# A change to a kernel

A Trainium2 kernel in raw Bass. Each change is traced through the code before it is run; then its result is given, and at the end why.

## The inputs

From the reference program:

~~~python
D_MODEL = 1024
BATCH = 1
SEQ = 512
DEPTH = 2
DN_HEADS = 8
DN_HEAD_DIM = 128
DN_WIDTH = DN_HEADS * DN_HEAD_DIM
DN_CONV = 5
DN_CHUNK = 64
SW_HEADS = 16
SW_KV_HEADS = 4
SW_HEAD_DIM = 64
SW_WINDOW = 128
SW_BLOCK = 128
ROPE_THETA = 10000.0
FFN_HIDDEN = ((8 * D_MODEL // 3 + 255) // 256) * 256
DN_ALPHA = (2.0 * DEPTH) ** 0.25
DN_BETA = (8.0 * DEPTH) ** -0.25
LN_EPS = 1e-5
RMS_EPS = 1e-6
COL_SIZES = (
    3 * DN_WIDTH,
    DN_WIDTH,
    2 * DN_HEADS,
    2 * DN_HEADS,
    SW_HEADS * SW_HEAD_DIM,
    SW_KV_HEADS * SW_HEAD_DIM,
    SW_KV_HEADS * SW_HEAD_DIM,
    2 * D_MODEL,
)
IN_COLS = sum(COL_SIZES)
kernel_name = "hybrid_deltanet_swa_deepnorm_encoder"
_drawn_inputs = setup_inputs
def setup_inputs(seed: int = 0) -> dict:
    key = jax.random.key(seed)
    ks = jax.random.split(key, 20)
    f32 = jnp.float32
    nrm = lambda k, shape, scale: jax.random.normal(k, shape, f32) * scale
    x = jax.random.normal(ks[0], (BATCH, SEQ, D_MODEL), f32)
    w_in = nrm(ks[1], (DEPTH, D_MODEL, IN_COLS), D_MODEL ** -0.5)
    conv_w = nrm(ks[2], (DEPTH, DN_CONV, 3 * DN_WIDTH), DN_CONV ** -0.5)
    a_log = jnp.log(jax.random.uniform(ks[3], (DEPTH, 2, DN_HEADS), f32, 1.0, 16.0))
    dt = jnp.exp(jax.random.uniform(ks[4], (DEPTH, 2, DN_HEADS), f32,
                                    math.log(1e-3), math.log(1e-1)))
    dt_bias = dt + jnp.log(-jnp.expm1(-dt))
    dn_norm_w = 1.0 + nrm(ks[5], (DEPTH, DN_HEAD_DIM), 0.02)
    sinks = nrm(ks[6], (DEPTH, SW_HEADS), 0.5)
    w_branch_a = nrm(ks[7], (DEPTH, DN_WIDTH, D_MODEL), DN_WIDTH ** -0.5)
    w_branch_b = nrm(ks[8], (DEPTH, SW_HEADS * SW_HEAD_DIM, D_MODEL),
                     (SW_HEADS * SW_HEAD_DIM) ** -0.5)
    w_out = nrm(ks[9], (DEPTH, D_MODEL, D_MODEL), D_MODEL ** -0.5 * DN_BETA)
    ln1_g = 1.0 + nrm(ks[10], (DEPTH, D_MODEL), 0.02)
    ln1_b = nrm(ks[11], (DEPTH, D_MODEL), 0.02)
    w_gate_up = nrm(ks[12], (DEPTH, D_MODEL, 2 * FFN_HIDDEN), D_MODEL ** -0.5)
    w_down = nrm(ks[13], (DEPTH, FFN_HIDDEN, D_MODEL), FFN_HIDDEN ** -0.5 * DN_BETA)
    ln2_g = 1.0 + nrm(ks[14], (DEPTH, D_MODEL), 0.02)
    ln2_b = nrm(ks[15], (DEPTH, D_MODEL), 0.02)
    return {"x": x, "w_in": w_in, "conv_w": conv_w, "a_log": a_log,
            "dt_bias": dt_bias, "dn_norm_w": dn_norm_w, "sinks": sinks,
            "w_branch_a": w_branch_a, "w_branch_b": w_branch_b, "w_out": w_out,
            "ln1_g": ln1_g, "ln1_b": ln1_b, "w_gate_up": w_gate_up,
            "w_down": w_down, "ln2_g": ln2_g, "ln2_b": ln2_b}
def setup_inputs(seed=0):
    import zlib
    import numpy as np
    out = dict(_drawn_inputs(seed))
    spreads = {}
    factors = {'dn_norm_w': 8.0, 'sinks': 8.0}
    for name, (base, spread) in spreads.items():
        noise = np.random.default_rng([zlib.crc32(name.encode()), seed]).standard_normal(out[name].shape)
        drawn = base * np.exp(spread * noise) if base else spread * noise
        out[name] = jnp.asarray(drawn.astype(out[name].dtype))
    for name, factor in factors.items():
        out[name] = (out[name] * factor).astype(out[name].dtype)
    return out
~~~

## The kernel

This version passes the check below. Parts that the changes do not touch are left out, as marked.

~~~python
from contextlib import ExitStack
import numpy as np
import concourse.bass as bass
from concourse import mybir
F32 = mybir.dt.float32
F32R = mybir.dt.float32r
BF16 = mybir.dt.bfloat16
F16 = mybir.dt.float16
I32 = mybir.dt.int32
ALU = mybir.AluOpType
ACT = mybir.ActivationFunctionType
AX_X = mybir.AxisListType.X
P = 128
SEQ = 512
D = 1024
DEPTH = 2
CHUNKS = SEQ // P
KT = D // P
# ... lines 19 to 21 left out
GROUPS = 4
HD = 64
GQ = 4
# ... lines 25 to 27 left out
ALPHA = (2.0 * DEPTH) ** 0.25
LN_EPS = 1e-5
RMS_EPS = 1e-6
ATT_SCALE = HD ** -0.5
NEG_BIG = 1.0e30
E_SCALE = 1024.0
# ... lines 34 to 51 left out
C_ID = 0
C_TRIF = P
C_TRIB = 2 * P
C_ALL = 3 * P
SIDE = [("k", 0), ("k", 1)] + [("q", n) for n in range(KT)] + [("v", 0), ("v", 1)]
ROPED = 2 + KT
FILL = []
# ... lines 59 to 69 stand in the diff
SHARE = dict(zip(SPOTS, (2, 1, 2, 1, 2, 1, 1, 2, 2, 2, 1, 1, 3, 1, 1, 3)))
SHARE_LAST = dict(zip(SPOTS, (2, 2, 2, 2, 2, 2, 2, 2, 3, 2, 2, 2, 3, 0, 0, 0)))
def share(h, spot):
    return (SHARE_LAST if h == HEADS - 1 else SHARE)[spot]
ISSUED = {}
_n = sum(AHEAD)
for _h in range(HEADS):
# ... lines 77 to 79 left out
T_G, T_NEG_CUM, T_EG, T_NEG_EG, T_BETA, T_NEG_BETA = range(6)
SMALL = 8
def trunk(nc, x_in, stream, w_ba, conv_w, a_log, dt_bias, dn_norm, sinks, ln_rows, ln_cols, consts, masks, trig_in, out):
    with ExitStack() as ctx:
        base = [nc.sbuf_base + (-nc.sbuf_base) % 64]
        def place(name, shape, dt, at=None):
            size = int(np.prod(shape[1:])) * (2 if dt in (BF16, F16) else 4)
            if at is None:
                at = base[0]
                base[0] += size + (-size) % 32
            return nc.alloc_sbuf_tensor_at(name, shape, dt, offset=at)
        def sem(name):
            return ctx.enter_context(nc.semaphore(name))
        PS = ctx.enter_context(nc.psum_tensor("PS", [P, 8, 512], F32))
# ... lines 94 to 107 left out
        mx, mn, es, den, rd = (place(f"att_{n}", [P, GQ], F32) for n in range(5))
        id_bf = place("id_bf", [P, P], BF16)
        id_16 = place("id_16", [P, P], F16)
        minus_two = place("minus_two", [P, P], F16)
        neg_bf = [place(f"neg_bf{r}", [P, P], BF16) for r in range(2)]
        cw = place("cw", [P, DEPTH * U_QKV, CONV], F32)
        dn_w = place("dn_w", [P, DEPTH], F32)
        ln_c = place("ln_c", [P, DEPTH * 2, 2, KT], F32)
# ... lines 116 to 121 stand in the diff
        ln_st = place("ln_st", [P, CHUNKS, 12], F32)
        ln_mv = place("ln_mv", [P, CHUNKS, 2], F32)
        ln_rs = place("ln_rs", [P, CHUNKS, 1], F32)
        ln_nm = place("ln_nm", [P, CHUNKS, 1], F32)
        big = base[0]
        KB = 1024
# ... lines 128 to 151 left out
        for r in range(2):
            at = work[0]
            NAl.append(head_buf(f"NAl{r}", blk, F16))
            V.append(head_buf(f"V{r}", blk, F16))
            NAT.append(place(f"NAT{r}", blk, F32, at))
            at = work[0]
            X.append(head_buf(f"X{r}", blk, F16))
            Y.append(head_buf(f"Y{r}", blk, F16))
            TMP.append(place(f"TMP{r}", blk, F32, at))
        S = [[head_buf(f"S{r}{odd}", [P, P]) for odd in range(2)] for r in range(2)]
# ... lines 162 to 174 left out
        kz = place("kz", [P, GROUPS, SEQ], F32, big + 112 * KB)
        pr = place("pr", [P, GQ, 3, P], F32, big + 96 * KB)
        pT = place("pT", [P, 3, 512], F32, big + 102 * KB)
        o_g = place("o_g", [P, CHUNKS, GQ * HD], F32, big + 108 * KB)
# ... lines 179 to 207 left out
        def released(l, p):
            return l * ((len(ORDER) + 1 - p % 2) // 2) + p // 2
# ... lines 210 to 212 left out
        def new_blocks(lev, upper):
            size = 1 << lev
            pairs = [(slice(at, at + size), slice(at + size, at + 2 * size)) for at in range(0, P, 2 * size)]
# ... lines 216 to 220 left out
        unit_done = sem("unit_done")
        w_hi_done = sem("w_hi_done")
        gate_pre = sem("gate_pre")
        ready_bf = sem("ready_bf")
# ... lines 225 to 280 left out
        fill_free = [sem(f"fill_free{p}") for p in range(2)]
# ... lines 282 to 295 left out
        z_silu = sem("z_silu")
# ... lines 297 to 301 left out
        stats_step = sem("stats_step")
        probs = sem("probs")
        den_step = sem("den_step")
        qs_mm = [sem(f"qs_mm{r}") for r in range(2)]
        sink_exp = sem("sink_exp")
        p_turned = sem("p_turned")
# ... lines 308 to 341 left out
        def _(sp):
            for c in range(CHUNKS // 2):
                sp.dma_start(x[:, c, :], x_in[:, c, :]).then_inc(x_loaded[c], 16)
            for l in range(0, DEPTH):
# ... lines 346 to 355 left out
            sp.wait_ge(x_affine, (DEPTH * 2 - 1) * 8 + 2)
            sp.dma_start(out[:, 2, :], x[:, 2, :]).then_inc(stored, 16)
            for half in range(2):
                sp.wait_ge(x_affine, (DEPTH * 2 - 1) * 8 + 5 + half)
# ... lines 360 to 363 left out
        def _(pool):
            for l in range(0, DEPTH):
                def rotate(j):
# ... lines 367 to 374 left out
                    if kind == "q":
                        TT(qx[:, n, :], qx[:, n, :], turned, ALU.add).then_inc(rope_done, 1)
                    else:
                        for half in range(2):
                            part = slice(half * HD, (half + 1) * HD)
                            TT(kz[part, n * 2 + half, :], qx[part, n, :], turned[part], ALU.add).then_inc(rope_done, 1)
                            pool.wait_ge(rope_done, l * (ROPED + 2) + j * 2 + half + 1)
                def split_ba():
# ... lines 383 to 387 left out
                    nc.gpsimd.tensor_tensor(parts[2], parts[0], parts[1].bitcast(F32), ALU.subtract).then_inc(ba_split, 1)
                for u in range(l * UNITS, (l + 1) * UNITS):
# ... lines 390 to 395 left out
                    for n, w in enumerate(parts):
# ... lines 397 to 399 left out
                        nc.gpsimd.tensor_tensor(wl[s][:, w], w_raw[s][:, w], wh[s][:, w].bitcast(F32),
                                                ALU.subtract).then_inc(split_done, 1)
                    f = u % UNITS - U_QKV - SLOTS
                    if 0 <= f < U_FILL and FILL[f][0] in "qk":
                        rotate(SIDE.index(FILL[f]))
                    f = u % UNITS - U_QKV - U_FILL - 2
                    if 0 <= f < KT // 2:
                        for i in (2 * f, 2 * f + 1):
                            pool.wait_ge(oz_hi, l * KT + i + 1)
                            nc.gpsimd.tensor_tensor(ozl[:, i, :], flat(raw[:, i, :, :]), ozh[:, i, :].bitcast(F32),
                                                    ALU.subtract).then_inc(oz_lo, 1)
            pool.wait_ge(ln_loaded, DEPTH * 64)
            for c in (0, 1):
                pool.wait_ge(x_norm, (DEPTH * 2 - 1) * 4 + c + 1)
                nc.gpsimd.tensor_tensor(x[:, c, :], x[:, c, :], ln_g[:], ALU.mult).then_inc(x_affine_pool, 1)
                pool.wait_ge(x_affine_pool, c * 2 + 1)
                nc.gpsimd.tensor_tensor(x[:, c, :], x[:, c, :], ln_b[:], ALU.add).then_inc(x_affine_pool, 1)
        @block.tensor
        def _(pe):
# ... lines 419 to 507 left out
            for l in range(0, DEPTH):
                def qkv_unit(i, s):
                    pe.wait_ge(conv_step, (l * U_QKV + i * 2 + s - 1) * (CONV - 1))
                    feature_unit(unit_ready(l * PAIRS + AT_QKV + i, s), s, xh, xl)
                def qkv_turn(i, s):
                    pe.wait_ge(conv_silu, l * U_QKV + i * 2 + s + 1)
                    for c in range(CHUNKS):
                        ins = nc.tensor.transpose(PS[:, 2 + s, c * P:(c + 1) * P],
# ... lines 516 to 522 stand in the diff
                                  k == 0, k == KT - 1)
                ins.then_inc(ba_mm, 1)
                def decay_inputs():
                    pe.wait_ge(baT_ready, l + 1)
                    settle(pe)
                    for c in range(CHUNKS):
                        ins = nc.tensor.transpose(PS[:, 5, c * 32:(c + 1) * 32], baT[:, c * P:(c + 1) * P],
# ... lines 530 to 538 left out
                def fill(count):
                    for p, k in STEPS[filled[0]:filled[0] + count]:
                        kind, n, f = ORDER[p]
                        bank = fill_bank(p)
                        if k == 0:
                            pe.wait_ge(fill_free[p % 2], released(l, p))
# ... lines 545 to 549 left out
                        elif kind == "t":
                            j = SIDE.index(("v", n))
# ... lines 552 to 556 left out
                        else:
                            pair, odd = divmod(AT_FILL * 2 + f, 2)
# ... lines 559 to 613 left out
                def head(h, s, more):
                    n = l * HEADS + h
                    for lev in range(1, 7):
                        for r in range(2):
                            if lev == 1:
                                pe.wait_ge(na_hi, n * 2 + r + 1)
                            pe.wait_ge(y_upd[r], n * 7 + lev)
# ... lines 621 to 624 left out
                        fill(share(h, f"L{lev}"))
                        for r in range(2):
                            if lev == 1 and r == 1:
                                pe.wait_ge(na_lo, n * 2 + 2)
                            pe.wait_ge(v_ready[r], n * 6 + lev)
                            pe.wait_ge(x_upd[r], n * 7 + lev)
# ... lines 631 to 634 left out
                            alone = lev in BLOCK_LEVELS
# ... lines 636 to 729 left out
                def score(n):
                    g, b = divmod(n, CHUNKS)
                    lo, hi = max(b - 1, 0), min(b + 2, CHUNKS)
                    for j in range(hi - lo):
                        masked = lo + j != b
                        for q in range(GQ):
                            ins = mm(PS[:, j, q * P:(q + 1) * P], qx[:, g // 2 * GQ + q, b * P:(b + 1) * P],
                                     kz[:, g, (lo + j) * P:(lo + j + 1) * P], start=q == 0, stop=not masked,
                                     skip_group_check=True)
                        if masked:
                            mask = neg_bf[0 if lo + j < b else 1]
                            ins = mm(PS[:, j, :].rearrange("p (q t) -> p q t", q=GQ), id_bf[:], rows(mask[:]),
                                     start=False, stop=True, skip_group_check=True)
                    ins.then_inc(scores, 1)
                def block_unit(n, first):
                    pair, odd = divmod(AT_ATT * 2 + n, 2)
# ... lines 746 to 761 left out
                for n in range(GROUPS * CHUNKS):
                    g, b = divmod(n, CHUNKS)
                    m = l * GROUPS * CHUNKS + n
                    lo, hi = max(b - 1, 0), min(b + 2, CHUNKS)
                    pe.wait_ge(probs, m * 4 + 4)
                    settle(pe)
                    if b > 0 and n < GROUPS * CHUNKS - 1:
                        score(n + 1)
                    if n == 0:
                        for p in range(2):
                            pe.wait_ge(fill_free[p], released(l + 1, p))
                    for j in range(hi - lo):
                        for q in range(GQ):
                            ins = nc.tensor.transpose(PS[:, 4 + j, q * P:(q + 1) * P], pr[:, q, j, :], ident)
                    ins.then_inc(p_turned, 1)
# ... lines 777 to 786 left out
                    for q in range(GQ):
# ... lines 788 to 816 left out
                if l < DEPTH - 1:
                    turn_normed(l, 1)
        @block.scalar
        def _(act):
            A = nc.scalar.activation
# ... lines 822 to 827 left out
            def store_normed(l, n):
                m = l * 2 + n
                def scaled(k):
# ... lines 831 to 833 left out
                    A(xf[k % 3][:], PS[:, k, :], ACT.Identity, bias=offset, scale=gain).then_inc(xf_act, 1)
# ... lines 835 to 850 left out
            for dst, src in ((cw[:], conv_w), (exp_a[:], a_log.partition_broadcast(P)),
                             (dtb[:], dt_bias.partition_broadcast(P)), (cst[:, P:], consts[:, P:]),
                             (lev_mask[:], masks),
                             (dn_w[:], dn_norm), (snk[:], sinks.partition_broadcast(P))):
# ... lines 855 to 860 left out
            A(exp_a[:], exp_a[:], ACT.Exp).then_inc(ready_bf, 1)
            for l in range(0, DEPTH):
# ... lines 863 to 868 left out
                def fill_out(upto):
                    for p in range(acted[0], upto):
                        kind, n, f = ORDER[p]
                        src = PS[:, fill_bank(p), :]
                        if f is not None:
                            unit_full(l * PAIRS + AT_FILL + f // 2, f % 2)
                        if kind in "zg":
                            nc.scalar.copy(flat(raw[:, n + (HEADS if kind == "g" else 0), :, :]),
                                           src).then_inc(fill_free[p % 2], 1)
                        elif kind == "t":
                            act.wait_ge(v_turned, l * 2 + n + 1)
                            act.wait_ge(rope_done, roped(l, ROPED - 1))
                            act.wait_ge(v_stored, l * 2 + n)
                            nc.scalar.copy(v_tok[:, :, n * P:(n + 1) * P],
                                           src.rearrange("p (c t) -> p c t", c=CHUNKS)).then_inc(v_stored, 1)
                            act.wait_ge(v_stored, l * 2 + n + 1)
                            act.sem_inc(fill_free[p % 2], 1)
                        elif kind in "qkv":
                            j = SIDE.index((kind, n))
                            straight, turned = side_tiles(j)
                            if j >= 2:
                                act.wait_ge(rope_done, roped(l, min(j, ROPED + 1) - 2))
                            elif l > 0:
                                act.wait_ge(x_parked, l * CHUNKS * 16)
                            nc.scalar.copy(straight, src).then_inc(side_raw, 1)
                            act.wait_ge(side_raw, l * len(SIDE) + j + 1)
                            if kind == "v":
                                act.sem_inc(fill_free[p % 2], 1)
                                continue
                            for a in range(4):
                                to, of = (slice(32 * q, 32 * q + 32) for q in (a, a ^ 1))
                                act.dma_start(turned[to], straight[of]).then_inc(side_shift[j % 2], 16)
                    acted[0] = max(acted[0], upto)
                def head_out(i):
# ... lines 903 to 908 stand in the diff
                    act.wait_ge(ba_mm, l * 2 + 1)
                    A(baT[:], PS[0:32, 4, :], ACT.Copy).then_inc(baT_ready, 1)
                def decay_curves():
                    act.wait_ge(gate_dve, l * 19 + 4)
                    A(sm[3][:], sm[2][:], ACT.Exp).then_inc(gate_act, 1)
                def decay_logs():
                    act.wait_ge(gate_dve, l * 19 + 5)
                    A(sm[5][:], sm[4][:], ACT.Ln).then_inc(gate_act, 1)
                    A(sm[9][:], ba[:, :, 0:16], ACT.Sigmoid).then_inc(gate_act, 1)
                def decay_exponents():
                    act.wait_ge(gate_dve, l * 19 + 13)
                    A(tab[:, :, T_EG].rearrange("p h r c -> p h (r c)"),
                      tab[:, :, T_NEG_CUM].rearrange("p h r c -> p h (r c)"), ACT.Exp,
                      scale=-1.0).then_inc(gate_act, 1)
                def key_norms():
                    act.wait_ge(gate_dve, l * 19 + 17)
                    A(rn[:], rn[:], ACT.Sqrt).then_inc(gate_act, 1)
                def conv_centre(i, s):
                    unit_full(l * PAIRS + AT_QKV + i, s)
                    w = cw[:, bass.ds(l * U_QKV + i * 2 + s, 1), MID:MID + 1].rearrange("p a b -> p (a b)")
                    A(conv_acc[s][:], PS[:, s, :], ACT.Copy, scale=w).then_inc(conv_centred, 1)
                def conv_activate(i, s):
                    act.wait_ge(conv_step, (l * U_QKV + i * 2 + s + 1) * (CONV - 1))
                    A(conv_act[s][:], conv_acc[s][:], ACT.Silu).then_inc(conv_silu, 1)
                def keep_tokens(i, s, squares):
                    act.wait_ge(tok_ready, l * U_QKV + i * 2 + s + 1)
                    if squares:
                        act.wait_ge(tok_stored, l * U_QKV + i * 2 + s + 1)
                        for c in range(CHUNKS):
                            A(sq[:, c, :], PS[:, 2 + s, c * P:(c + 1) * P], ACT.Square,
                              accum_out=rn[:, bass.ds(i * 2 + s, 1), c].rearrange("p a -> p a"))
# ... lines 940 to 946 left out
                def front_decays(m, t):
                    for r in range(2):
                        edge = P - 1 if r == 0 else 0
                        act.wait_ge(g_rows, m * 2 + r + 1)
                        A(egl[t][r][:], PS[:, 4 + r, :].rearrange("p (c t) -> p c t", c=CHUNKS)[:, :, edge], ACT.Exp)
                        for c in range(CHUNKS):
                            ins = A(DT[r][:, c, :], PS[:, 4 + r, c * P:(c + 1) * P], ACT.Exp,
                                    bias=ht[t][:, T_NEG_CUM, r, c:c + 1])
# ... lines 955 to 984 left out
                def head(h, s, more):
                    n = l * HEADS + h
                    for lev in range(1, 7):
                        for r in range(2):
                            act.wait_ge(vx_mm[r], n * 6 + lev)
                            if lev in BLOCK_LEVELS:
                                new = PS[:, 3 * r + 2, :].rearrange("p (c t) -> p c t", c=CHUNKS)
                                for a, b in new_blocks(lev, r == 1):
# ... lines 993 to 995 left out
                                copy(X[r][:].rearrange("p c t -> p (c t)"), PS[:, 3 * r + 2, :]).then_inc(x_upd[r], 1)
                        if lev % 2 == 0:
                            fill_out(ISSUED[h, f"L{lev}"])
                        if not more and lev == 1:
                            act.wait_ge(rno_dve, l * 4 + 1)
                            A(rno[:, 0:HEADS - 1, :], rno[:, 0:HEADS - 1, :], ACT.Sqrt).then_inc(rno_act, 1)
# ... lines 1002 to 1007 stand in the diff
                          scale=E_SCALE).then_inc(e_ready[r], 1)
                    if more:
                        front_turned(n + 1, 1 - s)
# ... lines 1011 to 1016 stand in the diff
                            c = chunk[r]
                            act.wait_ge(tr_mm[r], n * 4 + step + 1)
                            if step == 0:
                                act.wait_ge(bdl_done, n * 2 + r + 1)
                            A(VN[r][:], PS[:, r, 2 * P:3 * P], ACT.Copy,
                              scale=ht[s][:, T_BETA, r, c:c + 1]).then_inc(vn_ready[r], 1)
                            if step < CHUNKS - 1:
                                A(VS[r][:], PS[:, r, 2 * P:3 * P], ACT.Copy,
                                  scale=bdl[s][r][:, c:c + 1]).then_inc(vs_ready[r], 1)
                        if step in (1, 2) and not more:
                            fill_out(ISSUED[h, f"S{step - 1}"])
                        if step > 0:
                            for r in range(2):
                                c = chunk[r]
                                act.wait_ge(qs_mm[r], n * 3 + step)
                                A(O1[r][:], PS[:, 2 + r, 0:P], ACT.Copy,
                                  scale=ht[s][:, T_EG, r, c:c + 1]).then_inc(o1_ready[r], 1)
                        if step == 1:
                            if more:
                                front_decays(n + 1, 1 - s)
                            fill_out(ISSUED[h, "S0"])
                            if not more:
                                head_out(6)
                        if step == 2:
                            fill_out(ISSUED[h, "S1"])
                    fill_out(ISSUED[h, "S2"])
                    if more:
                        front_high(n + 1)
                        fill_out(ISSUED[h, "P2"])
                    act.wait_ge(o_sum, (n + 1) * 4)
                    for c in range(CHUNKS):
                        ins = A(raw[:, bass.ds(h + 2 * HEADS, 1), c, :].rearrange("p a t -> p (a t)"),
                                o_dn[:, bass.ds(h, 1), c, :].rearrange("p a t -> p (a t)"), ACT.Square,
                                accum_out=rno[:, bass.ds(h, 1), c].rearrange("p a -> p a"))
                    ins.then_inc(o_ss, 1)
                for i in range(0, HEADS // 2 - 1):
                    head(i * 2, 0, True)
                    head(i * 2 + 1, 1, True)
                head(HEADS - 2, 0, True)
# ... lines 1056 to 1064 stand in the diff
                        act.wait_ge(osw_t, l * KT + g * 2 + t + 1)
                        copy(swh[:, g * 2 + t, :], PS[:, bank, :]).then_inc(osw_hi, 1)
# ... lines 1067 to 1082 stand in the diff
                        unit_full(l * PAIRS + AT_ATT + (n - 1) // 2, (n - 1) % 2)
                        copy(gate_b[:, n - 1, :], PS[:, 3, :]).then_inc(att_free, 1)
                    if n < KT // 2:
                        for i in (2 * n, 2 * n + 1):
                            act.wait_ge(oz_ready, l * KT + i + 1)
                            copy(ozh[:, i, :], flat(raw[:, i, :, :])).then_inc(oz_hi, 1)
                    act.wait_ge(p_turned, m + 1)
                    copy(pT[:, 0, :], PS[:, 4, :]).then_inc(pT_act, 1)
                    if n == KT - 1:
                        for j in range(KT):
                            A(gate_a[:, j, :], gate_a[:, j, :], ACT.Sigmoid).then_inc(gate_sig, 1)
                group_out(GROUPS - 1)
                act.wait_ge(scores, (l + 1) * GROUPS * CHUNKS)
                for c in range(CHUNKS):
                    act.dma_start(x[:, c, :], (x_in if l == 0 else x_park)[:, c, :]).then_inc(x_back, 16)
                for j in range(KT):
                    A(gate_b[:, j, :], gate_b[:, j, :], ACT.Sigmoid).then_inc(gate_sig, 1)
                act.wait_ge(o_scaled, (l + 1) * GROUPS * CHUNKS)
                if l < DEPTH - 1:
                    act.wait_ge(pv_mm, (l + 1) * GROUPS * CHUNKS)
# ... lines 1103 to 1113 left out
                def normed(n):
                    m = l * 2 + n
                    for c in range(CHUNKS):
                        act.wait_ge(ln_var, m * 4 + c + 1)
                        A(ln_rs[:, c, :], ln_rs[:, c, :], ACT.Sqrt).then_inc(ln_sqrt, 1)
                        act.wait_ge(ln_factor, m * 8 + c * 2 + 2)
                        w = slice(0, D if c < CHUNKS - 1 else D // 2)
                        A(x[:, c, w], x[:, c, w], ACT.Identity, bias=ln_nm[:, c, :],
                          scale=ln_rs[:, c, :]).then_inc(x_norm, 1)
                normed(0)
                store_normed(l, 0)
                for i in range(0, FT // 2):
                    for j in range(2):
                        n = (l * 11 + i) * 2 + j
                        unit_full(l * PAIRS + AT_GU + i * 2 + j, 0)
                        A(sg[j][:], PS[:, 2 * j, :], ACT.Silu).then_inc(ff_silu, 1)
                        act.wait_ge(ff_h, n + 3)
                        A(hh[:, bass.ds(i * 2 + j, 1), :].rearrange("p a t -> p (a t)"), hf[j][:],
                          ACT.Copy).then_inc(ff_hi, 1)
                if l == DEPTH - 1:
                    norm_rows(l, 1)
                normed(1)
                if l < DEPTH - 1:
                    store_normed(l, 1)
        @block.vector
        def _(dve):
            TT = nc.vector.tensor_tensor
            TS = nc.vector.tensor_scalar
            STT = nc.vector.scalar_tensor_tensor
            def store_lo(hi_done, base_count, hi, lo, done):
                for k in range(KT):
                    dve.wait_ge(hi_done, base_count + k + 1)
                    TT(lo[:, k, :], PS[:, k, :], hi[:, k, :].bitcast(F32), ALU.subtract).then_inc(done, 1)
            def unit_full(pair, s):
                dve.wait_ge(unit_done, pair * 2 + s + 1)
            store_lo(x_hi, 0, xh, xl, x_lo)
            dve.wait_ge(small_loaded, 16 * SMALL)
            nc.vector.tensor_copy(id_bf[:], ident).then_inc(ready_bf, 1)
            nc.vector.tensor_copy(id_16[:], ident).then_inc(ready_bf, 1)
            TS(minus_two[:], ident, -2.0, None, ALU.mult).then_inc(ready_bf, 1)
# ... lines 1154 to 1162 stand in the diff
                dve.wait_ge(x_t, m * 8 + 16)
                dve.wait_ge(x_norm, m * 4 + 4)
                dve.wait_ge(x_norm_tail, m + 1)
                TT(x[:, c, :], x[:, c, :], ln_g[:], ALU.mult).then_inc(x_affine, 1)
            def output_offset(l, n, c):
                m = l * 2 + n
                dve.wait_ge(x_affine, m * 8 + c + 1)
                TT(x[:, c, :], x[:, c, :], ln_b[:], ALU.add).then_inc(x_affine, 1)
            for l in range(0, DEPTH):
# ... lines 1172 to 1175 left out
                bias = dtb[:, bass.ds(l * 16, 16)].unsqueeze(1).broadcast_to([P, CHUNKS, 16])
                ea = exp_a[:, bass.ds(l * 16, 16)].unsqueeze(1).broadcast_to([P, CHUNKS, 16])
                def decay_inputs():
                    dve.wait_ge(ba_mm, l * 2 + 2)
                    link(nc.vector.tensor_copy(ba[:].rearrange("p c n -> p (c n)"), PS[:, 5, 0:128]), 1)
                    link(TT(sm[0][:], ba[:, :, 16:32], bias, ALU.add), 2)
                    link(TS(sm[1][:], sm[0][:], -1.0, None, ALU.mult), 3)
                    link(TT(sm[2][:], sm[0][:], sm[1][:], ALU.min), 4)
                def decay_rates():
                    dve.wait_ge(gate_act, l * 5 + 1)
                    link(TS(sm[4][:], sm[3][:], 1.0, None, ALU.add), 5)
                    link(STT(sm[6][:], sm[4][:], 1.0, sm[3][:], ALU.subtract, ALU.subtract), 6)
# ... lines 1188 to 1190 left out
                    link(TT(sm[5][:], sm[5][:], sm[7][:], ALU.subtract), 9)
                    nc.vector.scalar_tensor_tensor(sm[1][:], sm[0][:], 0.0, sm[5][:], ALU.max,
                                                   ALU.add).then_inc(gate_pre, 1)
                    dve.wait_ge(gate_pre, l + 1)
                    link(TT(sm[8][:], sm[1][:], ea, ALU.mult), 10)
                def decay_tables():
                    for r in range(2):
                        ins = TS(tab[:, :, T_G, r, :].rearrange("p h c -> p c h"), sm[8][:, :, r * 8:(r + 1) * 8], -1.0,
# ... lines 1199 to 1201 left out
                    for r in range(2):
                        ins = TS(tab[:, :, T_NEG_CUM, r, :].rearrange("p h c -> p c h"),
# ... lines 1204 to 1207 left out
                    for kind, sign in ((T_BETA, 1.0), (T_NEG_BETA, -1.0)):
                        for r in range(2):
                            ins = TS(tab[:, :, kind, r, :].rearrange("p h c -> p c h"), sm[9][:, :, r * 8:(r + 1) * 8],
                                     sign, None, ALU.mult)
                        link(ins, 14 + (kind == T_NEG_BETA))
                def decay_signs():
                    dve.wait_ge(gate_act, l * 5 + 4)
                    link(TS(tab[:, :, T_NEG_EG].rearrange("p h r c -> p h (r c)"),
                            tab[:, :, T_EG].rearrange("p h r c -> p h (r c)"), -1.0, None, ALU.mult), 16)
                def key_norms():
                    dve.wait_ge(tok_stored, l * U_QKV + 2 * HEADS + 1)
                    link(TS(rn[:], rn[:], RMS_EPS, None, ALU.add), 17)
                def key_scales():
                    dve.wait_ge(gate_act, l * 5 + 5)
                    link(nc.vector.reciprocal(rn[:], rn[:]), 18)
                    link(TS(rn[:, 0:HEADS, :], rn[:, 0:HEADS, :], float(P) ** -0.5, None, ALU.mult), 19)
# ... lines 1224 to 1254 left out
                def conv_pair(i):
                    for s in range(2):
                        tile = l * U_QKV + i * 2 + s
                        dve.wait_ge(conv_centred, tile + 1)
                        for step, tap in enumerate((0, 1, 3, 4)):
# ... lines 1260 to 1264 left out
                            STT(conv_acc[s][:, lo:hi], PS[:, s, lo + d:hi + d], w, conv_acc[s][:, lo:hi], ALU.mult,
                                ALU.add).then_inc(conv_step, 1)
                for g in range(GROUPS):
# ... lines 1268 to 1291 left out
                def fill_out(upto):
                    for p in range(timed[0], upto):
                        kind, n, f = ORDER[p]
                        src = PS[:, fill_bank(p), :]
                        if kind in "qk":
                            j = SIDE.index((kind, n))
                            dve.wait_ge(trig_loaded, l * 16 + 16)
                            dve.wait_ge(side_raw, l * len(SIDE) + j + 1)
                            if j >= 2:
                                dve.wait_ge(rope_done, roped(l, j - 2))
                            TT(qx[:, n, :], src, trig[:, 0, :], ALU.mult).then_inc(rope_cos, 1)
                            dve.wait_ge(rope_cos, l * ROPED + j + 1)
                            dve.sem_inc(fill_free[p % 2], 1)
                        elif kind == "o":
                            dve.wait_ge(on_turned, l * HEADS + n + 1)
                            dve.wait_ge(z_silu, l * HEADS + n + 1)
                            z = flat(raw[:, n, :, :])
                            STT(z, src, dn_w[:, l:l + 1], z, ALU.mult, ALU.mult).then_inc(oz_ready, 1)
                            dve.wait_ge(oz_ready, l * HEADS + n + 1)
                            dve.sem_inc(fill_free[p % 2], 1)
                    timed[0] = max(timed[0], upto)
                def head(h, s, more):
# ... lines 1314 to 1316 left out
                    def output(step):
                        for r in range(2):
# ... lines 1319 to 1327 left out
                            TT(o if step < CHUNKS // 2 else OT[r][:], PS[:, 2 + r, P:2 * P], O1[r][:],
                               ALU.add).then_inc(o_out[r], 1)
                        if step >= CHUNKS // 2:
                            for r in range(2):
# ... lines 1332 to 1334 left out
                                TT(o, o, OT[r][:], ALU.add).then_inc(o_sum, 1)
                    for lev in range(1, 7):
                        for r in range(2):
                            dve.wait_ge(v_mm[r], n * 6 + lev)
                            if lev == 1:
                                dve.wait_ge(y_upd[r], n * 7 + 1)
                            TT(V[r][:], bank(3 * r), rows(y_mask[r][lev]), ALU.mult).then_inc(v_ready[r], 1)
                        if lev == 1:
                            for r in range(2):
                                dve.wait_ge(na_hi, n * 2 + r + 1)
                                TT(NAl[r][:], bank(4 + r), NAh[r][:], ALU.subtract).then_inc(na_lo, 1)
                        for r in range(2):
                            dve.wait_ge(xv_mm[r], n * 6 + lev)
                            if lev in BLOCK_LEVELS:
                                for a, b in new_blocks(lev, r == 0):
                                    ins = nc.vector.tensor_copy(Y[r][a, :, b], bank(3 * r + 1)[a, :, b])
                                ins.then_inc(y_upd[r], 1)
                            else:
                                TT(Y[r][:], bank(3 * r + 1), Y[r][:], ALU.add).then_inc(y_upd[r], 1)
                        if lev in (3, 5):
                            fill_out(ISSUED[h, f"L{lev - 1}"])
                        if not more and lev == 1:
                            dve.wait_ge(o_ss, l * HEADS + HEADS - 1)
                            TS(rno[:, 0:HEADS - 1, :], rno[:, 0:HEADS - 1, :], 1.0 / P, RMS_EPS, ALU.mult,
                               ALU.add).then_inc(rno_dve, 1)
                        if not more and lev == 2:
# ... lines 1361 to 1364 left out
                    fill_out(ISSUED[h, "L6"])
                    for r in range(2):
                        dve.wait_ge(y_fix[r], n + 1)
                        STT(YF[r][:], bank(3 * r), 1.0 / E_SCALE, Y[r][:], ALU.mult, ALU.add).then_inc(y_done[r], 1)
                    for step in range(CHUNKS):
                        for r in range(2):
                            c = step if r == 0 else CHUNKS - 1 - step
                            if step > 0:
                                dve.wait_ge(ks_mm[r], n * 3 + step)
                                STT(R[r][:], PS[:, r, 0:P], ht[s][:, T_NEG_EG, r, c:c + 1], value(c), ALU.mult,
                                    ALU.add).then_inc(r_ready[r], 1)
                        if step > 0:
                            output(step - 1)
                        if step >= 2 and more:
                            fill_out(ISSUED[h, ("E", "S0")[step - 2]])
                        if step >= 1 and not more:
                            fill_out(ISSUED[h, f"S{step - 1}"])
# ... lines 1382 to 1385 left out
                        if step < CHUNKS - 1:
                            for r in range(2):
# ... lines 1388 to 1391 left out
                                else:
                                    dve.wait_ge(s_ready[r], n * 3 + step)
                                    STT(S[r][step % 2][:], S[r][(step - 1) % 2][:], egl[s][r][:, c:c + 1],
                                        PS[:, r, P:2 * P], ALU.mult,
                                        ALU.add).then_inc(s_ready[r], 1)
# ... lines 1397 to 1399 left out
                        front_start(n + 1, 1 - s)
                    fill_out(ISSUED[h, "P2" if more else "S2"])
                for i in range(0, HEADS // 2 - 1):
                    head(i * 2, 0, True)
                    head(i * 2 + 1, 1, True)
                head(HEADS - 2, 0, True)
                head(HEADS - 1, 1, False)
                dve.wait_ge(o_ss, (l + 1) * HEADS)
                TS(rno[:, HEADS - 1, :], rno[:, HEADS - 1, :], 1.0 / P, RMS_EPS, ALU.mult, ALU.add).then_inc(rno_dve, 1)
                fill_out(ORDER.index(("o", 3, None)))
                dve.wait_ge(rno_act, l * 2 + 2)
                nc.vector.reciprocal(rno[:, HEADS - 1, :], rno[:, HEADS - 1, :]).then_inc(rno_dve, 1)
                def stats(n):
                    g, b = divmod(n, CHUNKS)
                    m = l * GROUPS * CHUNKS + n
                    lo, hi = max(b - 1, 0), min(b + 2, CHUNKS)
                    sinks_of = snk[:, l * 16 + g * GQ:l * 16 + (g + 1) * GQ]
# ... lines 1417 to 1427 stand in the diff
                        dve.wait_ge(osw_hi, l * KT + i + 1)
                        dve.wait_ge(oz_lo, (l + 1) * KT)
                        TT(swl[:, i, :], PS[:, bk, :], swh[:, i, :].bitcast(F32), ALU.subtract).then_inc(osw_lo, 1)
                def branch_a(i):
                    dve.wait_ge(gate_sig, l * 2 * KT + i + 1)
                    unit_full(l * PAIRS + AT_ATT + (KT + i) // 2, i % 2)
                    TT(gate_a[:, i, :], gate_a[:, i, :], PS[:, 3, :], ALU.mult).then_inc(att_free, 1)
                stats(0)
                fill_out(len(ORDER))
                for n in range(GROUPS * CHUNKS):
# ... lines 1438 to 1443 stand in the diff
                    dve.wait_ge(den_step, m * 2 + 1)
                    nc.vector.reciprocal(rd[:], den[:]).then_inc(den_step, 1)
                    if b == 0 and g > 0:
# ... lines 1447 to 1454 stand in the diff
                    ins.then_inc(pT_dve, 1)
                    if b == 0:
                        stats(n + 1)
                    dve.wait_ge(den_step, m * 2 + 2)
                    dve.wait_ge(pv_mm, m + 1)
                    TT(o_g[:, b, :].rearrange("p (q k) -> p q k", q=GQ),
                       PS[:, 7, 0:GQ * HD].rearrange("p (q k) -> p q k", q=GQ), cols(rd[:], HD),
                       ALU.mult).then_inc(o_scaled, 1)
                branch_a(KT - 1)
                group_out(GROUPS - 1)
                for i in range(KT):
# ... lines 1466 to 1471 left out
                    TT(gate_b[:, i, :], gate_a[:, i, :], gate_b[:, i, :], ALU.add).then_inc(mg_sum, 1)
                    dve.wait_ge(mg_hi, n + 1)
                    TT(mgl[:, i, :], gate_b[:, i, :], mgh[:, i, :].bitcast(F32), ALU.subtract).then_inc(mg_lo, 1)
                def norm(n):
                    m = l * 2 + n
                    final = m == DEPTH * 2 - 1
                    def summed(c):
# ... lines 1479 to 1482 left out
                        STT(halves, halves, ALPHA, PS[:, 2 * c:2 * c + 2, :], ALU.mult, ALU.add).then_inc(ln_sum, 1)
                    def summed_half(half):
# ... lines 1485 to 1489 left out
                        STT(x[:, 3, w], x[:, 3, w], ALPHA, PS[:, 6 + half, :], ALU.mult, ALU.add).then_inc(ln_sum, 1)
# ... lines 1491 to 1497 left out
                    def variance(c):
# ... lines 1499 to 1502 left out
                        TS(ln_rs[:, c, :], ln_mv[:, c, 1:2], LN_EPS, None, ALU.add).then_inc(ln_var, 1)
                    def factors(c):
# ... lines 1505 to 1507 left out
                        TS(ln_nm[:, c, :], ln_mv[:, c, 0:1], ln_rs[:, c, :], -1.0, ALU.mult,
# ... lines 1509 to 1523 left out
                    TS(x[:, 3, 512:], x[:, 3, 512:], ln_mv[:, 3, 0:1], ln_rs[:, 3, :], ALU.subtract,
                       ALU.mult).then_inc(x_norm_tail, 1)
                    if final:
# ... lines 1527 to 1530 left out
                        TT(x[:, 2, :], x[:, 2, :], ln_b[:], ALU.add).then_inc(x_affine, 1)
# ... lines 1532 to 1538 left out
                        for half in range(2):
                            w = slice(half * 512, (half + 1) * 512)
                            dve.wait_ge(x_affine, m * 8 + 4 - half)
                            TT(x[:, 3, w], x[:, 3, w], ln_b[:, w], ALU.add).then_inc(x_affine, 1)
                        return
                    def scaled(k):
# ... lines 1545 to 1547 left out
                        TS(xf[k % 3][:], PS[:, k, :], gain, offset, ALU.mult, ALU.add).then_inc(xf_dve, 1)
                    def low_part(k):
                        dve.wait_ge(x_hi, m * 8 + 8 + k + 1)
                        TT(xl[:, k, :], xf[k % 3][:], xh[:, k, :].bitcast(F32), ALU.subtract).then_inc(x_lo, 1)
# ... lines 1552 to 1575 left out
                for i in range(0, FT // 2):
                    for j in range(2):
# ... lines 1578 to 1584 left out
                        TT(lo, hf[j][:], hi.bitcast(F32), ALU.subtract).then_inc(ff_lo, 1)
# ... lines 1586 to 1602 left out
def kernel(x, w_in, conv_w, a_log, dt_bias, dn_norm_w, sinks, w_branch_a, w_branch_b, w_out,
# ... lines 1604 to 1609 left out
    for l in range(DEPTH):
# ... lines 1611 to 1616 left out
        for n in range(KT):
            first = n // GQ * 2 * GQ + n % GQ
            tiles["q", n] = feature_tiles(heads[:, [first, first + GQ]].reshape(D, P))[0]
# ... lines 1620 to 1622 left out
        units.append(np.stack([tiles[key] for key in FILL]))
# ... lines 1624 to 1630 left out
    stream = np.concatenate(units).reshape(DEPTH, PAIRS, 2, P, 1024)
# ... lines 1632 to 1634 left out
    arrays = {
        "x_in": np.asarray(x).reshape(CHUNKS, P, D).transpose(1, 0, 2),
        "stream": stream,
        "w_ba": w_in[:, :, 4096:4128].reshape(DEPTH, KT, P, 32).transpose(0, 2, 1, 3),
        "conv_w": np.asarray(conv_w).reshape(DEPTH, CONV, U_QKV, P).transpose(3, 0, 2, 1).reshape(P, DEPTH * U_QKV, CONV),
# ... lines 1640 to 1644 left out
        "ln_cols": np.stack([np.asarray(a) for a in (ln1_g, ln1_b, ln2_g, ln2_b)], axis=1).reshape(
            DEPTH * 2, 2, KT, P).transpose(3, 0, 1, 2),
# ... lines 1647 to 1657 left out
~~~

## The check

Each version is built for the chip and then run in the instruction-level simulator with its race detector on. The run must end, and the outputs must be finite and agree with the reference within bounds. A version can fail by a data race, a semaphore race, a deadlock, NaN or inf, wrong values, a read of memory that it has not written, or a refusal by the build. The simulator fills memory that was never written with NaN and refuses most reads of bytes that still belong to an earlier tile.

## Change 1, to the kernel above

~~~diff
--- before.py
+++ after.py
@@ -59,11 +59,11 @@
 for _h in range(0, HEADS, 2):
     _a, _b, _c = SIDE[_h // 2 * 3:_h // 2 * 3 + 3]
     FILL += [("z", _h), ("g", _h), _a, _b, ("z", _h + 1), ("g", _h + 1), _c]
+FILL[-7:] = [("z", 6), ("g", 6), ("q", 7), ("z", 7), ("g", 7), ("v", 0), ("v", 1)]
 ORDER = [(kind, n, f) for f, (kind, n) in enumerate(FILL)]
 _at = {(kind, n): p for p, (kind, n, f) in enumerate(ORDER)}
-ORDER = (ORDER[:_at["v", 0] + 1] + [("o", 0, None), ORDER[_at["z", 7]], ("t", 0, None), ("o", 1, None), ("o", 2, None),
-       ORDER[_at["g", 7]], ("o", 3, None), ("o", 4, None), ORDER[_at["v", 1]], ("o", 5, None), ("o", 6, None),
-       ("t", 1, None), ("o", 7, None)])
+ORDER = (ORDER[:_at["v", 0]] + [("o", 0, None), ORDER[_at["v", 0]], ("o", 1, None), ("o", 2, None), ("t", 0, None),
+       ("o", 3, None), ("o", 4, None), ORDER[_at["v", 1]], ("o", 5, None), ("o", 6, None), ("t", 1, None), ("o", 7, None)])
 STEPS = [(p, k) for p, (kind, n, f) in enumerate(ORDER) for k in range(1 if f is None else KT)]
 SPOTS = ("L1", "L2", "L3", "L4", "L5", "L6", "E", "T", "F", "S0", "S1", "S2", "S3", "P1", "P2", "P3")
 AHEAD = (2, 4)
@@ -116,6 +116,7 @@
         exp_a = place("exp_a", [P, DEPTH * 16], F32)
         dtb = place("dtb", [P, DEPTH * 16], F32)
         snk = place("snk", [P, DEPTH * 16], F32)
+        neg_snk = place("neg_snk", [P, DEPTH * 16], F32)
         tab = place("tab", [P, HEADS, 6, 2, CHUNKS], F32)
         rn = place("rn", [P, 2 * HEADS, CHUNKS], F32)
         rno = place("rno", [P, HEADS, CHUNKS], F32)
@@ -516,7 +517,7 @@
                                                   conv_act[s][:, c * P:(c + 1) * P], ident)
                     ins.then_inc(tok_ready, 1)
                 feature_pair(l * PAIRS + AT_QKV, l * 16)
-                pe.wait_ge(ready_bf, 7)
+                pe.wait_ge(ready_bf, 8)
                 pe.wait_ge(ba_split, l * 2 + 2)
                 for k in range(KT):
                     ins = product(PS[0:32, 4, :], bah[:, k, :], bal[:, k, :], xh[:, k, :], xl[:, k, :],
@@ -903,6 +904,7 @@
                     for c in range(CHUNKS):
                         ins = A(o_dn[:, i, c, :], o_dn[:, i, c, :], ACT.Copy, scale=rno[:, i, c:c + 1])
                     ins.then_inc(on_ready, 1)
+                def z_out(i):
                     z = flat(raw[:, i, :, :])
                     A(z, z, ACT.Silu).then_inc(z_silu, 1)
                 def decay_inputs():
@@ -1002,6 +1004,7 @@
                         if not more and lev > 1:
                             act.wait_ge(rno_dve, l * 4 + 2)
                             head_out(lev - 2)
+                            z_out(lev - 2)
                     for r in range(2):
                         act.wait_ge(e_mm[r], n + 1)
                         A(V[r][:].rearrange("p c t -> p (c t)"), PS[:, 3 * r, :], ACT.Copy,
@@ -1011,6 +1014,8 @@
                         fill_out(ISSUED[h, "E"])
                     else:
                         head_out(5)
+                        for i in (5, 6, 7):
+                            z_out(i)
                     for step in range(CHUNKS):
                         chunk = (step, CHUNKS - 1 - step)
                         for r in range(2):
@@ -1056,9 +1061,22 @@
                 head(HEADS - 1, 1, False)
                 act.wait_ge(rno_dve, l * 4 + 3)
                 A(rno[:, HEADS - 1, :], rno[:, HEADS - 1, :], ACT.Sqrt).then_inc(rno_act, 1)
-                fill_out(ORDER.index(("o", 5, None)))
+                def probabilities(n):
+                    g, b = divmod(n, CHUNKS)
+                    m = l * GROUPS * CHUNKS + n
+                    nb = min(b + 2, CHUNKS) - max(b - 1, 0)
+                    act.wait_ge(stats_step, m * 3 + 2)
+                    if n > 0:
+                        act.wait_ge(p_turned, m)
+                        act.wait_ge(den_step, m * 2)
+                    for q in range(GQ):
+                        A(pr[:, q, 0:nb, :], PS[:, 0:nb, q * P:(q + 1) * P], ACT.Exp, bias=mn[:, q:q + 1],
+                          scale=ATT_SCALE, accum_out=den[:, q:q + 1]).then_inc(probs, 1)
+                    act.wait_ge(stats_step, m * 3 + 3)
+                    A(es[:], es[:], ACT.Exp).then_inc(sink_exp, 1)
                 act.wait_ge(rno_dve, l * 4 + 4)
                 head_out(HEADS - 1)
+                probabilities(0)
                 fill_out(len(ORDER))
                 def group_out(g):
                     for t, bank in ((0, 2), (1, 6)):
@@ -1067,16 +1085,8 @@
                 for n in range(GROUPS * CHUNKS):
                     g, b = divmod(n, CHUNKS)
                     m = l * GROUPS * CHUNKS + n
-                    nb = min(b + 2, CHUNKS) - max(b - 1, 0)
-                    act.wait_ge(stats_step, m * 4 + 3)
                     if n > 0:
-                        act.wait_ge(p_turned, m)
-                        act.wait_ge(den_step, m * 2)
-                    for q in range(GQ):
-                        A(pr[:, q, 0:nb, :], PS[:, 0:nb, q * P:(q + 1) * P], ACT.Exp, bias=mn[:, q:q + 1],
-                          scale=ATT_SCALE, accum_out=den[:, q:q + 1]).then_inc(probs, 1)
-                    act.wait_ge(stats_step, m * 4 + 4)
-                    A(es[:], es[:], ACT.Exp).then_inc(sink_exp, 1)
+                        probabilities(n)
                     if b == 0 and g > 0:
                         group_out(g - 1)
                     if 1 <= n <= KT:
@@ -1154,9 +1164,10 @@
             for r in range(2):
                 TS(neg_bf[r][:], tri[r], 1.0, NEG_BIG, ALU.subtract, ALU.mult).then_inc(ready_bf, 1)
             nc.vector.memset(ln_rs[:], 0.0).then_inc(ready_bf, 1)
+            TS(neg_snk[:], snk[:], -1.0, None, ALU.mult).then_inc(ready_bf, 1)
             for s in range(2):
                 dve.sem_inc(ff_h, 1)
-            dve.wait_ge(ready_bf, 7)
+            dve.wait_ge(ready_bf, 8)
             def output_gain(l, n, c):
                 m = l * 2 + n
                 dve.wait_ge(ln_loaded, m * 32 + 32)
@@ -1417,11 +1428,11 @@
                     dve.wait_ge(scores, m + 1)
                     nc.vector.tensor_reduce(mx[:], PS[:, 0:hi - lo, :].rearrange("p j (q t) -> p q j t", q=GQ),
                                             mybir.AxisListType.XY, ALU.max).then_inc(stats_step, 1)
-                    dve.wait_ge(stats_step, m * 4 + 1)
-                    STT(mx[:], mx[:], ATT_SCALE, sinks_of, ALU.mult, ALU.max).then_inc(stats_step, 1)
-                    dve.wait_ge(stats_step, m * 4 + 2)
-                    TS(mn[:], mx[:], -1.0, None, ALU.mult).then_inc(stats_step, 1)
-                    TT(es[:], sinks_of, mx[:], ALU.subtract).then_inc(stats_step, 1)
+                    dve.wait_ge(stats_step, m * 3 + 1)
+                    STT(mn[:], mx[:], -ATT_SCALE, neg_snk[:, l * 16 + g * GQ:l * 16 + (g + 1) * GQ], ALU.mult,
+                        ALU.min).then_inc(stats_step, 1)
+                    dve.wait_ge(stats_step, m * 3 + 2)
+                    TT(es[:], sinks_of, mn[:], ALU.add).then_inc(stats_step, 1)
                 def group_out(g):
                     for t, bk in ((0, 2), (1, 6)):
                         i = g * 2 + t
@@ -1438,6 +1449,8 @@
                     g, b = divmod(n, CHUNKS)
                     m = l * GROUPS * CHUNKS + n
                     lo, hi = max(b - 1, 0), min(b + 2, CHUNKS)
+                    if n > KT:
+                        branch_a(n - 1 - KT)
                     dve.wait_ge(probs, m * 4 + 4)
                     dve.wait_ge(sink_exp, m + 1)
                     TT(den[:], den[:], es[:], ALU.add).then_inc(den_step, 1)
@@ -1447,8 +1460,6 @@
                         group_out(g - 1)
                     if b > 0 and n < GROUPS * CHUNKS - 1:
                         stats(n + 1)
-                    if n > KT:
-                        branch_a(n - 1 - KT)
                     dve.wait_ge(p_turned, m + 1)
                     for j in range(1, hi - lo):
                         ins = nc.vector.tensor_copy(pT[:, j, :], PS[:, 4 + j, :])
~~~

### Trace

1. Hunks in order.
- `FILL[-7:]` is rewritten: z7 and g7 move before v0. `ORDER` is rebuilt, which changes the fill sequence and the two fill banks with `fill_free[p % 2]`.
- A new SBUF tile `neg_snk` of 128 bytes per partition is placed.
- `ready_bf` waits rise from 7 to 8 (PE, DVE), with one new `TS` on DVE.
- `head_out` loses its Silu, which becomes `z_out`, called at levels 2 to 6 and three times at E of the last head (`raw`, `z_silu`).
- On ACT, `fill_out(ORDER.index(("o", 5, None)))` is removed. `probabilities(n)` is factored out, and `probabilities(0)` runs before `fill_out(len(ORDER))`.
- `stats` goes from four `stats_step` increments to three.
- `branch_a` moves to the top of its DVE trip.

2. `ready_bf`. ACT increments once (`exp_a`). DVE increments for `id_bf`, `id_16`, `minus_two`, two `neg_bf`, `ln_rs`, and now `neg_snk`. That makes 1 + 3 + 2 + 1 + 1 = 8, which matches both waits. `snk` is loaded under `small_loaded`, awaited before these lines. DVE itself waits for 8, so `neg_snk` is complete before `stats` reads it.

3. `stats`. `mn` = min(-scale·max, -sink) = -max(scale·max, sink), the old value. `es` = sink + `mn`, as before. Increments per n are reduce, `STT`, `TT`: three. The waits are m*3+1 and m*3+2 on DVE and m*3+2 and m*3+3 on ACT. All counts agree. `neg_snk` is a plain SBUF tensor operand sliced [P, 4], like `sinks_of`, so the operand is legal.

4. Positions in the new `ORDER`. `FILL` ends with z6 21, g6 22, q7 23, z7 24, g7 25, v0 26, v1 27. `ORDER[:_at["v", 0]]` is 26 entries, p = 0 to 25. Then: o0 26, v0 27, o1 28, o2 29, t0 30, o3 31, o4 32, v1 33, o5 34, o6 35, t1 36, o7 37. The length is 38 as before, so `released(l, p)` = l*19 + p//2 for both parities. The units f still appear in ascending order, so the weight ring is read in sequence.

5. Steps. Each unit takes 8 steps, each o or t takes 1. z7 covers steps 192 to 199, g7 200 to 207, o0 is 208, v0 209 to 216, o1 217, o2 218. `SHARE` sums to 26, so from `sum(AHEAD)` = 6 the last head begins at 6 + 7*26 = 188. With `SHARE_LAST` the count is 200 at L6, 202 at E, 204 at T, 207 at F, 209 at S0, 211 at S1, 213 at S2, 216 at S3. The lines that fill `ISSUED` are left out. The running `_n` and the name indicate the number of entries whose steps are all issued.

6. Is z7 in `raw` before `z_out(7)`? At level 6 ACT runs `fill_out(ISSUED[h, "L6"])`; 200 steps complete p = 24, so z7 is copied there. `z_out(7)` follows `head_out(5)` on the same engine. No printed wait between them covers that copy: `rno_dve` l*4+2 is met earlier, and p = 26, the next user of that bank, comes only at step 208. Several activations separate the two. The Trainium skill's VectorE page warns that a same-engine read-after-write needs a semaphore or an intervening instruction, and reports one intervening operation as enough on DVE. Whether the detector objects here stays open: a possible race, not a certain one. `z_silu` is still raised in the order 0 to 7, so `l * HEADS + n + 1` means the same thing.

7. Who frees the banks at the tail of the last head? Until its end, ACT's last call is `fill_out(ISSUED[h, "S2"])`. At 213 steps v0 is half issued, so `acted[0]` reaches 27 and covers p up to 26. v0 (p = 27) is not copied there. Even at S3, with 216 steps, v0 lacks step 216.

8. Does the ACT tail still reach v0 in time? After the heads ACT runs: wait `rno_dve` l*4+3, Sqrt with `rno_act`, then `act.wait_ge(rno_dve, l * 4 + 4)`, then `head_out(HEADS - 1)`, `probabilities(0)`, and only then `fill_out(len(ORDER))`. The removed call stood before the l*4+4 wait and would have processed everything up to p = 33.

9. What raises `rno_dve` to l*4+4? DVE raises it once at level 1 and, by the level-2 wait on ACT, a second time in the left-out lines. The third is the `TS` on head 7 after `o_ss`. The fourth is the reciprocal, which follows `fill_out(ORDER.index(("o", 3, None)))`. With the new `ORDER` that index is 31, so DVE must first finish o0, o1 and o2.

10. Can DVE finish o2? Its `"o"` branch waits `on_turned` for `l * HEADS + 3`, which PE's transposes of o2 supply. o2 is p = 29, and at k == 0 PE executes `pe.wait_ge(fill_free[p % 2], released(l, p))`: `fill_free[1]` must reach 14 in layer 0. The odd entries below 29 are 1, 3, ..., 27, which is exactly 14, so the release of p = 27 is needed. p = 27 is v0, and its release is `act.sem_inc(fill_free[p % 2], 1)` in the `"v"` branch of ACT's `fill_out`. No other engine releases a v entry.

11. The cycle closes. ACT waits for `rno_dve` = 4. DVE, before that increment, waits for `on_turned` = 3. PE, before o2, waits for `fill_free[1]` = 14. ACT's copy of v0, the fourteenth release, sits behind its own wait. In the old order p = 27 was t0, copied before the wait, and v0 was p = 24. Sequencer waits are in program order, so timing cannot break this.

12. Could the unseen `ISSUED` definition rescue it? It would have to report 28 entries at S2, while v0's last step is issued after S3. Counting merely started entries would do that, but it would contradict the name. This remains the main doubt.

13. Remaining places, briefly. `probabilities(0)` before the last `fill_out` would also leave v1's release behind `scores`; the PE lines that place `score(0)` are left out. `branch_a(n - 1 - KT)` at the top waits for `gate_sig`, raised at n == KT - 1, and for a unit of an earlier trip; nothing printed contradicts this move.

14. Weighing. The circular wait among ACT, DVE and PE at the tail of layer 0 holds on every schedule. The z7 copy followed by Silu on ACT is only a possible race. The forecast is a hang, with the simulator stopping on engines that wait for one another.

Verdict before the run: it deadlocks (chance of passing: 6 in 100).

### Result

The version failed with a data race.

~~~text
RaceCondition: Single-core race (core 0)
READ(raw_90) without proper synchronization with prior op WRITE(raw_90) which is Activation instruction #655, but this READ is only synchronized with Activation instructions through #647.
Prior Instruction I-18881 : ACT TensorCopy wait:S[unit_done]>=49 out=[dt.float32@raw_90_set+3584:[[12288, 128], [1, 512]]] in=[dt.float32@PS_set+3072:[[4096, 128], [1, 512]]]  update:S[fill_free0]++1
Current Instruction I-18898 : ACT Activation out=[dt.float32@raw_90_set+3584:[[12288, 128], [1, 512]]] in=[dt.float32@raw_90_set+3584:[[12288, 128], [1, 512]], 0, 1, 0] func=ActivationFunctionType.Silu  update:S[z_silu]++1
~~~

## Trying a fix

Step 6 found it: Silu I-18898 reads raw_90+3584, head 7, which copy I-18881 (#655) wrote; ACT is synchronized only through #647. A wait for that copy's fill_free0 increment supplies the order. The v0 release of steps 8 to 11 is moved ahead too.

~~~diff
--- before.py
+++ after.py
@@ -906,4 +906,6 @@
                     ins.then_inc(on_ready, 1)
                 def z_out(i):
+                    p = _at["z", i]
+                    act.wait_ge(fill_free[p % 2], released(l, p) + 1)
                     z = flat(raw[:, i, :, :])
                     A(z, z, ACT.Silu).then_inc(z_silu, 1)
@@ -1062,4 +1064,5 @@
                 act.wait_ge(rno_dve, l * 4 + 3)
                 A(rno[:, HEADS - 1, :], rno[:, HEADS - 1, :], ACT.Sqrt).then_inc(rno_act, 1)
+                fill_out(ORDER.index(("o", 3, None)))
                 def probabilities(n):
                     g, b = divmod(n, CHUNKS)
~~~

For z7, p = 24, the wait asks for l*19 + 13, the count its copy gives; PE orders each later release of that bank after it. The new fill_out(31) copies v0 and t0 before rno_dve l*4+4, so PE reaches o2 and o4. The copy at L6 supports counting only finished entries, so the hang was likely next. Left-out overlaps of pr and the left-out place of score(0) remain the risk of the early probabilities(0). Chance of passing: 80 in 100.

The patched version passed the check.

The run bears out the wait in `z_out` and the `fill_out` placed before `act.wait_ge(rno_dve, l * 4 + 4)`, as a pair; it was not made on a chip, and neither edit ran alone. The hang was never seen, and the reading of `ISSUED` behind it guesses at left-out lines. The race is cured. Given up: `probabilities(0)` again follows the copies of v0 and t0; only v1's and t1's still come after it.

## Why change 1 failed

The rule comes from the check: program order on ACT does not order a read after a write.

In the old kernel Silu of z7 stood in `head_out(HEADS - 1)`, behind `rno_dve` at l*4+4. z7 was p = 26, and its `fill_free[0]` release let PE transpose o1 (p = 28), which DVE finished before the reciprocal.

The second fault is inferred from the printed lines together with a reading of the left-out lines that fill `ISSUED`, and no run showed it: a queue must not wait for an event that needs a release standing later on the same queue.

For the chip this is unclear. The Trainium skill's VectorE page measures stale reads between consecutive operations and finds one intervening DVE operation enough; here several ACT instructions intervene. For ScalarE it reports an accumulator output read stale as the next operation's scale, which is a different pair.

The trace in hindsight. Step 6 found the exact pair and noted "No printed wait between them covers that copy", then left it open because "Several activations separate the two". That carried a chip measurement on DVE over to a checker that demands a semaphore. The code showed the convention: DVE waits on its own `stats_step` and `den_step`, and Pool on its own `x_affine_pool`, before reading what it has just written. The finding was certain for this check, not "only a possible race".

Step 14 also misranked it. The Silu is issued at E of the last head, ahead of the tail where the cycle sits, so the race is met first even if the cycle is real.

The deadlock of steps 9 to 11 was not run, because the check stopped earlier. Its arithmetic holds on the printed lines, with p = 27 the fourteenth odd release. The patched version copies v0 before the wait that closed the cycle, so it does not have that cycle. Step 13's worry about `score(0)` did not stop it: v1's copy still stands behind `probabilities(0)`, and the version passed.

To carry over. When an instruction is moved earlier on its own queue, check which wait used to cover its last writer, even a writer on the same engine. Count an uncovered read after write as a certain race for this checker, and rank it by where it is issued.
